# A change to a kernel

A Trainium2 kernel in Tile. Each change is traced through the code before it is run; then its result is given, and at the end why.

## The inputs

From the reference program:

~~~python
D_MODEL = 1024
BATCH = 1
SEQ = 256
DEPTH = 2
GRID_W = 64
ROPE_THETA = 500000.0
Q_BLOCK = 128
A_HEADS = 4
A_HEAD_DIM = 64
A_ROT = A_HEAD_DIM // 4
A_Q = A_HEADS * 2 * A_HEAD_DIM
A_K = A_HEADS * 2 * A_HEAD_DIM
A_V = A_HEADS * 2 * A_HEAD_DIM
B_HEADS = 8
B_NOPE = 64
B_ROPE = 32
B_V = 64
B_Q_RANK = 256
B_KV_RANK = 128
C_HEADS = 16
C_HEAD_DIM = 64
C_WIDTH = C_HEADS * C_HEAD_DIM
NA_ROWS = 8
NA_COLS = 16
N_GROUPS = 4
EXPERTS_PER_GROUP = 8
N_EXPERTS = N_GROUPS * EXPERTS_PER_GROUP
TOP_K = 2
D_EXPERT = 512
MOE_BLOCK = 128
DN_ALPHA = (2 * DEPTH) ** 0.25
DN_BETA = (8 * DEPTH) ** -0.25
LN_EPS = 1e-5
RMS_EPS = 1e-6
EVEN_IN = A_Q + A_K + A_V + B_Q_RANK + B_KV_RANK + B_ROPE
EVEN_SPLITS = (A_Q, A_Q + A_K, A_Q + A_K + A_V, A_Q + A_K + A_V + B_Q_RANK,
               A_Q + A_K + A_V + B_Q_RANK + B_KV_RANK)
EVEN_OUT = A_HEADS * 2 * A_HEAD_DIM + B_HEADS * B_V
N_EVEN = (DEPTH + 1) // 2
N_ODD = DEPTH // 2
DEPTH_2 = 1
D_MIX = D_MODEL
D_LRU = D_MIX // 2
def setup_inputs(seed=0):
    out = dict(first_inputs(seed))
    for name, value in second_inputs(seed + 1).items():
        if name != "x":
            out[name + "_2"] = value
    return out
def setup_inputs(seed=0):
    import zlib
    import numpy as np
    out = dict(_drawn_inputs(seed))
    spreads = {}
    factors = {'even_lam_k2': 3.211,
     'even_subln_g': 5.215,
     'even_q_norm_g': 8.0,
     'even_kv_norm_g': 8.0,
     'odd_rel_bias': 23.407,
     'b_router_group': 4.393,
     'b_router_expert': 6.351,
     'lru_gate_a_b_2': 31.081,
     'lru_gate_x_b_2': 8.0,
     'ret_norm_gain_2': 3.044,
     'ffn_conv_b_2': 4.514,
     'lru_norm_gain_2': 2.892,
     'norm2_gain_2': 3.235}
    for name, (base, spread) in spreads.items():
        noise = np.random.default_rng([zlib.crc32(name.encode()), seed]).standard_normal(out[name].shape)
        drawn = base * np.exp(spread * noise) if base else spread * noise
        out[name] = __import__('jax').numpy.asarray(drawn.astype(out[name].dtype))
    for name, factor in factors.items():
        out[name] = (out[name] * factor).astype(out[name].dtype)
    return out
~~~

## The kernel

This version passes the check below. Parts that the changes do not touch are left out, as marked.

~~~python
import math
from contextlib import ExitStack
import numpy as np
import concourse.bass as bass
import concourse.tile as tile
from concourse import mybir
from concourse.bass import ds
from concourse._compat import with_exitstack
F32 = mybir.dt.float32
F32R = mybir.dt.float32r
BF = mybir.dt.bfloat16
I32 = mybir.dt.int32
# ... lines 13 to 37 left out
for _n, _w in (("cw", 16), ("cb", 4), ("ba", 4), ("bx", 4), ("lam", 4), ("lg", 4), ("rg", 4),
# ... lines 39 to 43 left out
ROWS = ["ln1_g0", "ln1_b0", "ln2_g0", "ln2_b0", "ln1_g1", "ln1_b1", "ln2_g1", "ln2_b1", "n1", "n2", "fin"]
@with_exitstack
def two_blocks(ctx, tc, I, out, dbg=None):
    nc = tc.nc
    PSUM = bass.MemoryType.PSUM
    ctx.enter_context(tc.manual_schedule())
    keep = ctx.enter_context(tc.tile_pool(name="keep", bufs=1))
    ringp = ctx.enter_context(tc.tile_pool(name="ring", bufs=NSLOT))
    tiny = ctx.enter_context(tc.tile_pool(name="tiny", bufs=2))
    ca = keep.tile([128, CA_W], F32, name="ca")
    rows = keep.tile([128, 256], F32, name="rows")
    res = keep.tile([128, 2, 1024], F32, name="res")
    ttp = ctx.enter_context(tc.tile_pool(name="tt", bufs=1))
    def fresh():
        nonlocal thi, tlo
        t = ttp.tile([128, 4096], F32R, tag="tt", name="tokT")
# ... lines 60 to 71 left out
    def flat(n, i=None):
        a = I[n] if i is None else I[n][i]
        w = a.shape[1]
# ... lines 75 to 83 left out
    def expert_chunks(l):
        wg, wu, wd = I["w_gate"], I["w_up"], I["w_down"]
        for e in range(NE):
            for s in range(2):
                g = wg[l, e].rearrange("(p k) f -> p k f", k=8)[:, 4 * s:4 * s + 4, :]
                u = wu[l, e].rearrange("(p k) f -> p k f", k=8)[:, 4 * s:4 * s + 4, :]
                ix["gu", l, e, s] = add_chunk((slice(0, 2048), "p (k f) -> p k f", g),
# ... lines 91 to 110 left out
    for i in range(6):
        ix["up", 2 * i] = flat("up", 2 * i)
        ix["down", i] = flat("down", i)
        ix["up", 2 * i + 1] = flat("up", 2 * i + 1)
    ring = {}
    state = {"next": 0, "hold": 0, "tt": None, "last": 0}
    def issue(into=None):
# ... lines 118 to 122 left out
        for sl, pat, src in chunks[k]:
            d = t[:, sl]
            if pat:
                d = d.rearrange(pat, f=src.shape[2])
            nc.sync.dma_start(d, src)
        ring[k] = t
    def borrow(last):
        state["tt"], state["last"] = state["next"], last
        issue(ttp.tile([128, 4096], F32, tag="tt", name="ttr"))
# ... lines 132 to 151 left out
    def view(t, o, shape):
        n = 1
        for s in shape:
            n *= s
        a = t[:, o:o + n]
        if len(shape) == 2:
            a = a.rearrange("p (a b) -> p a b", b=shape[1])
        elif len(shape) == 3:
            a = a.rearrange("p (a b c) -> p a b c", b=shape[1], c=shape[2])
        return a
    def dump(name, ap):
        if dbg is not None and name in dbg:
# ... lines 164 to 168 left out
    def split(hi, lo, src):
        nc.scalar.activation(hi, src, AF.Copy)
        nc.vector.tensor_tensor(lo, src, hi.bitcast(F32), op=OP.subtract)
    def rstd_of(pool, ss, n, mean, eps, post=1.0, name="rstd"):
        v = pool.tile([128, n], F32, name=name + "v")
        nc.vector.tensor_scalar(v, ss, mean / post ** 2, eps / post ** 2, op0=OP.mult, op1=OP.add)
        r = pool.tile([128, n], F32, name=name)
        h = nhalf[:, :n] if n <= 4 else nhalf[:, 0:1].to_broadcast([128, n])
        nc.gpsimd.tensor_tensor(r, v, h, op=OP.pow)
        return r
    def cut(a, h):
        if isinstance(a, list):
            return a[h].rearrange("p (k q) -> p k q", q=128)
        if len(a.shape) == 3:
            return a[:, 4 * h:4 * h + 4, :]
        return a[:, h * 512:(h + 1) * 512].rearrange("p (k q) -> p k q", q=128)
    def nat(a, h):
# ... lines 186 to 195 stand in the diff
                                 start=True, stop=True)
            nc.scalar.activation(cut(dst, h), p.rearrange("p a (k q) -> p (a k) q", q=128), AF.Copy)
    def keep_warm(o, n, t):
        for _ in range(n):
            nc.tensor.matmul(o, ident, t, start=True, stop=True)
# ... lines 201 to 218 stand in the diff
            split(thi[:, g * 4:g * 4 + 4, c * 128:(c + 1) * 128],
                  tlo[:, g * 4:g * 4 + 4, c * 128:(c + 1) * 128], p)
            if g == 0 and between:
                r = between()
        return r
    class Pieces:
        def __init__(self, pool, order, nb, first=(), ahead=None):
            self.pool, self.ready, self.todo, self.nb = pool, [], list(order), nb
            self.n, self.first = 0, list(first)
            self.fill(ahead)
        def buf(self):
            if self.first:
                t = self.first.pop(0)
# ... lines 232 to 274 left out
    def form1(P, outs, W=None, lead=0, between=None):
        def mm(kt, c, w):
            s = slice(c * 128, c * 128 + 128)
            mm3(outs[c], thi[:, kt, s], tlo[:, kt, s], *w, kt == 0, kt == 7)
        ws = [P.next(False) for _ in range(lead)]
        for c in range(2):
            for kt in range(lead):
                mm(kt, c, ws[kt])
            if c == 0 and between:
                between()
        P.fill()
        for kt in range(8):
            if kt >= lead:
                w = P.next()
                for c in range(2):
                    mm(kt, c, w)
            if W:
                W.tick()
    def form2(P, o, W=None):
        for q in range(2):
            hi, lo = P.next()
# ... lines 296 to 301 left out
    def form_out(P, outs, rows, first, last, W=None):
        def mm(c, k, h, w):
            s = slice(c * 128, c * 128 + 128)
            mm3(outs[c][h], rows[k][0][:, s], rows[k][1][:, s], *w, first and k == 0, last and k == 3)
        order = [(k, h) for k in range(4) for h in range(2)]
        held = min(4, P.nb - 1) if last else 0
        for k, h in order[:8 - held]:
            w = P.next()
# ... lines 310 to 313 left out
        w = [P.next(False) for _ in range(held)]
# ... lines 315 to 319 left out
    def add_norm(outs, scale, us, g, b, junk, R):
# ... lines 321 to 325 left out
        def add(c):
            for h in range(2):
                r = res[:, c, h * 512:(h + 1) * 512]
                v.scalar_tensor_tensor(r, r, scale, outs[c][h], op0=OP.mult, op1=OP.add, accum_out=sums[:, c, h:h + 1])
        def centre(c):
            v.tensor_scalar(nmu[:, c:c + 1], sums[:, c, 0:1], sums[:, c, 1:2], -1.0 / 1024, op0=OP.add, op1=OP.mult)
            nc.scalar.activation(junk, res[:, c, :], AF.Square, bias=nmu[:, c:c + 1], accum_out=ss[:, c:c + 1])
            v.scalar_tensor_tensor(us[c], res[:, c, :], nmu[:, c:c + 1], g, op0=OP.add, op1=OP.mult)
            rs[c] = rstd_of(tiny, ss[:, c:c + 1], 1, 1.0 / 1024, LN_EPS, name=f"lnr{c}")
        def fin(c):
            v.scalar_tensor_tensor(res[:, c, :], us[c], rs[c], b, op0=OP.mult, op1=OP.add)
# ... lines 337 to 345 left out
        for _ in range(R.LEAD):
            next(t[0])
        for _ in t[0]:
            next(t[1])
        for _ in t[1]:
            pass
    def acc_norm(outs, us, g, b, junk, mid):
# ... lines 353 to 376 left out
        def fin(c):
            for h in range(2):
                v.scalar_tensor_tensor(cut(res[:, c, :], h), cut(us[c], h), R[c], cut(b, h), op0=OP.mult, op1=OP.add)
# ... lines 380 to 389 left out
    def rms_norm(c, g, u):
        ss = tiny.tile([128, 1], F32, name="rss")
        nc.scalar.activation(u[:, c, :], res[:, c, :], AF.Square, accum_out=ss)
# ... lines 393 to 395 left out
        for h in range(2):
            nc.vector.scalar_tensor_tensor(cut(u[:, c, :], h), cut(res[:, c, :], h), r, cut(g, h), op0=OP.mult, op1=OP.mult)
        yield
    RB = {}
    def router_bias(l, bank):
        wr = cav("wr").rearrange("p (l k f) -> p l k f", l=2, k=8)[:, l]
        p = bank([36], "rbp")
        for k in range(8):
            nc.tensor.matmul(p[0:36, 0:1], wr[:, k, :], cav("lb")[:, l * 8 + k:l * 8 + k + 1], start=k == 0, stop=k == 7)
        t = tiny.tile([36, 1], F32, name="rbc", bufs=1)
        nc.vector.tensor_copy(t, p[0:36, 0:1])
        yield
        p = bank([36], "rbp")
        nc.tensor.matmul(p, t.to_broadcast([36, 128]), ident[0:36, 0:36], start=True, stop=True)
        RB[l] = tiny.tile([128, 36], F32, name=f"rtb{l}", bufs=1)
        nc.vector.tensor_tensor(RB[l], p, cav("br").rearrange("p (l f) -> p l f", l=2)[:, l], op=OP.add)
        yield
    class Route:
# ... lines 414 to 421 left out
        def logits(self, c, u):
# ... lines 423 to 430 left out
            if c == 0:
                self.spare = self.bank([256], "wup")
            keep_warm(self.spare, 1, rows)
            for k in range(8):
                nc.tensor.matmul(o, x[k // 4][:, k % 4, :], self.wr[:, k, :], start=k == 0, stop=k == 7)
            if c:
                keep_warm(self.spare, 8, rows)
# ... lines 438 to 483 left out
                nc.scalar.activation(W[:, c], self.E[:, c], AF.Exp, bias=nm[:, c])
            for c in range(2):
                v.tensor_tensor_reduce(out=W[:, c], in0=W[:, c], in1=self.A[:, c], scale=1.0, scalar=0.0,
                                       op0=OP.mult, op1=OP.add, accum_out=den[:, c])
            v.tensor_tensor(den, den, sg, op=OP.mult)
            v.reciprocal(den, den)
            for c in range(2):
                v.tensor_scalar(W[:, c], W[:, c], den[:, c], None, op0=OP.mult)
            return W
    trib = keep.tile([128, 128], BF, name="trib")
    onesb = keep.tile([128, 1], BF, name="onesb")
    lneps = keep.tile([128, 1], F32, name="lneps")
    nc.vector.memset(lneps, LN_EPS)
# ... lines 497 to 505 stand in the diff
            for a, i in (("x", 0), ("w", 0), ("x", 1), ("w", 1), ("x", 2), ("x", 3), ("w", 2), ("w", 3)):
                if a == "x":
                    nc.sync.dma_start(xT[:, 2 * i:2 * i + 2, :], I["xT"][:, 2 * i:2 * i + 2, :])
                else:
                    nc.sync.dma_start(t[:, 832 * i:832 * i + 832], I["ev_in4"][:, 832 * i:832 * i + 832])
            ce = pool.tile([128, CE_W], F32, name="ce")
            def cev(n):
                o, w = CE[n]
                return ce[:, o:o + w]
            sa, sb, sc = scratch("sa"), scratch("sb"), scratch("sc")
            so = scratch("so", F32R)
            wb = piece_bufs(1, "wbe")
            issue()
# ... lines 519 to 523 left out
            nc.sync.dma_start(rows, I["rows"])
# ... lines 525 to 537 left out
            P = Pieces(wb + [pool.tile([128, 2, 512], F32R, name="wb4")], whole(ix["ev", 3], 416) + whole(ix["ev", 0]) + whole(ix["ev", 1]) + whole(ix["ev", 2])
                       + whole(ix["evo", 1]) + whole(ix["evo", 0]), 5, ahead=0)
            for i in range(4):
                split(thi[:, 2 * i:2 * i + 2], tlo[:, 2 * i:2 * i + 2], xT[:, 2 * i:2 * i + 2])
                P.fill(min(2 * i + 2, 4))
            for c in range(2):
                nc.sync.dma_start(res[:, c, :], I["x"][c * 128:(c + 1) * 128, :])
            W = Weave()
# ... lines 546 to 556 left out
            def rope(dst, src, tab, nh, half, c):
# ... lines 558 to 562 left out
                nc.vector.tensor_tensor(a, src, C, op=OP.mult)
                nc.vector.tensor_tensor(b, src, S, op=OP.mult)
                nc.vector.tensor_tensor(dst[:, :, 0:half], a[:, :, 0:half], b[:, :, half:], op=OP.add)
                nc.vector.tensor_tensor(dst[:, :, half:], a[:, :, half:], b[:, :, 0:half], op=OP.add)
            ta = cev("ropea").rearrange("p (c s d) -> p c s d", c=2, s=2)
            tb = cev("ropeb").rearrange("p (c s d) -> p c s d", c=2, s=2)
            def qk_evac(j, c, o):
                src = o.rearrange("p (h d) -> p h d", d=64)
                dst = qk_tok[:, j, c, :].rearrange("p (h d) -> p h d", d=64)
                nc.scalar.activation(dst[:, :, 16:], src[:, :, 16:], AF.Copy)
                rope(dst[:, :, 0:16], src[:, :, 0:16], ta, 8, 8, c)
# ... lines 574 to 765 left out
            gb = view(sa, 0, [2, 1024])
            put(37, load_row, "ln1_g0", gb[:, 0, :])
            put(37, load_row, "ln1_b0", gb[:, 1, :])
# ... lines 769 to 772 left out
            rb = router_bias(0, bank)
            for t in (38, 40):
                put(t, next, rb)
            o = [bank([416], "hl") for _ in range(2)]
            form1(P, o, W)
            l_norm(o)
            for j in range(2):
                o = [bank([512], "hq") for _ in range(2)]
                form1(P, o, W)
                for c in range(2):
                    qk_evac(j, c, o[c])
            o = [bank([512], "hv") for _ in range(2)]
            form1(P, o, W)
            nc.scalar.activation(v_d[:, 0, :], o[0], AF.Copy)
            nc.vector.tensor_copy(v_d[:, 1, :], o[1])
            mo = [[bank([512], "mo") for _ in range(2)] for _ in range(2)]
            form_out(P, mo, rows_of(lhi, llo, 0), True, False, W)
            W.flush()
            issue()
            nc.vector.tensor_copy(trib, cav("tri"))
            nc.vector.tensor_copy(onesb, cav("ones"))
            form_out(P, mo, rows_of(thi, tlo, 0), False, True)
            add_norm(mo, ALPHA, [sa[:, 1024 * c:1024 * c + 1024] for c in (2, 3)], gb[:, 0, :], gb[:, 1, :],
                     ce.bitcast(BF)[:, 0:1024], R)
            for _ in range(2):
                issue()
            borrow(ix["dn", 0, NE - 4])
            dump("x1_0", res)
            return R
    R = even()
    if dbg is not None and "x1_0" in dbg:
        return
# ... lines 805 to 824 stand in the diff
            cnt = pool.tile([128, 1], F32, name="cnt")
            cnti = pool.tile([128, 1], I32, name="cnti")
            posT = pool.tile([32, 256], BF, name="posT")
            identa = pool.tile([128, 128], F32, name="identa")
            selb = pool.tile([32, 32], BF, name="selb")
            def gates():
                W = G["w"] = R.gates()
                v.scalar_tensor_tensor(over, pos, float(CAP) + 0.5, W, op0=OP.is_gt, op1=OP.mult)
                v.tensor_copy(cnti, cnt)
# ... lines 834 to 844 stand in the diff
                t = G[g] = pool.tile([128, 2, 2, 64], F32, name="oneh")
                for c in range(2):
                    v.tensor_tensor(t[:, c], pos[:, c, 2 * g:2 * g + 2, None].to_broadcast([128, 2, 64]),
# ... lines 848 to 862 stand in the diff
                                         start=c == 0, stop=c == 1)
                    if k == 2:
                        yield
                d = xg[:, u * 4:(u + 1) * 4]
                if u:
                    nc.scalar.activation(d, p, AF.Copy)
                else:
# ... lines 870 to 881 stand in the diff
                    for k in range(4):
                        kt = half * 4 + k
                        for j in range(2):
                            nc.tensor.matmul(gu[j * 64:(j + 1) * 64], xg[:, kt, s], t[:, :, k, j * 256:(j + 1) * 256],
# ... lines 886 to 892 stand in the diff
                        scatter(e // 2 - 1, 0)
                h = pool.tile([128, 256], F32, name="h", bufs=1)
                nc.scalar.activation(h, gu[:, 0, :], AF.Silu)
# ... lines 896 to 902 stand in the diff
                t = pool.tile([128, 256], F32, name="pm")
                v.tensor_scalar(t, p, cav("slot"), WS.pop(g), op0=OP.is_equal, op1=OP.mult)
# ... lines 905 to 917 stand in the diff
                        nc.tensor.matmul(y[c * 64:(c + 1) * 64], hT[:, k % 2, (k // 2) * 64:(k // 2) * 64 + 64],
                                         t[:, k, c * 512:(c + 1) * 512], start=k == 0, stop=k == 3)
                done(ix["dn", l, e])
                for c in range(2):
                    d = ys[e % 2 * 64:e % 2 * 64 + 64, c, :]
                    if c == e % 2:
                        nc.scalar.activation(d, y[c * 64:(c + 1) * 64], AF.Copy)
                    else:
                        v.tensor_copy(d, y[c * 64:(c + 1) * 64])
            def scatter(g, m):
                for c in range(2):
                    nc.tensor.matmul(acc[m][c], PM[g][:, m * 128:(m + 1) * 128], ys[:, c, :], start=g == 0, stop=g == NE // 2 - 1)
            def overflow():
                f = ttp.tile([128, 4096], F32, tag="tt", name="ovf")
                ox = f[:, 0:1024].rearrange("p (k q) -> p k q", k=8)
                ow = f[:, 1024:1536]
# ... lines 934 to 941 stand in the diff
                    for c in range(2):
                        for g in range(2):
                            for k in range(4):
                                nc.tensor.transpose(p4[:, k, :], res[:, c, (g * 4 + k) * 128:(g * 4 + k + 1) * 128], ident)
                            v.tensor_copy(ox[:, g * 4:g * 4 + 4], p4)
                        with tc.For_i(0, NE, 1) as e:
                            wg = I["w_gate"][l][ds(e, 1)].rearrange("o (p k) f -> (o p) k f", k=8)
                            wu = I["w_up"][l][ds(e, 1)].rearrange("o (p k) f -> (o p) k f", k=8)
                            wd = I["w_down"][l][ds(e, 1)].rearrange("o (k p) f -> (o p) k f", p=128)
                            v.tensor_copy(oc, over[:, c, ds(e, 1)])
                            for fh in range(2):
                                fs = slice(fh * 256, fh * 256 + 256)
                                for k in range(8):
                                    nc.gpsimd.dma_start(ow[:, 0:256], wg[:, k, fs])
                                    nc.gpsimd.dma_start(ow[:, 256:512], wu[:, k, fs])
                                    nc.tensor.matmul(gu, ox[:, k, :], ow,
                                                     start=k == 0, stop=k == 7)
                                nc.scalar.activation(oh[:, fs], gu[:, 0:256], AF.Silu)
                                v.tensor_tensor(oh[:, fs], oh[:, fs], gu[:, 256:512], op=OP.mult)
                            v.tensor_scalar(oh, oh, oc, None, op0=OP.mult)
                            for k in range(4):
                                nc.tensor.transpose(p4[:, k, :], oh[:, k * 128:(k + 1) * 128], ident)
                            v.tensor_copy(hT, p)
                            for dh in range(2):
                                for k in range(4):
                                    nc.gpsimd.dma_start(ow, wd[:, k, dh * 512:(dh + 1) * 512])
                                    nc.tensor.matmul(acc[c][dh], hT[:, k * 128:(k + 1) * 128], ow, start=False, stop=False)
# ... lines 969 to 975 stand in the diff
                                         G[0][:, c].rearrange("p a b -> p (a b)"), start=c == 0, stop=c == 1)
                if i:
                    nc.scalar.activation(xg[:, 2:4], p, AF.Copy)
                else:
                    v.tensor_copy(xg[:, 0:2], p)
            for e in range(NE):
                g = e // 2
                if e == NE - 4:
                    state["hold"] = 1
                elif e == NE - 1 - (keep_slots - 2) // 3:
                    state["hold"] += keep_slots - 1
                if e % 2 and e + 1 < NE:
                    onehot(g + 1)
                gate_up(e)
                f = iter(())
                if e == 0:
                    places()
                elif e == NE - 2:
                    f = rows_in((bname, lb), *([("n1", u1)] * l))
                    next(f)
                elif e % 2 and e < NE - 1:
                    if e == NE - 3:
# ... lines 998 to 1004 stand in the diff
                    next(f)
                if e and e % 2 == 0:
                    scatter(g - 1, 1)
                d = down(e)
                next(d)
                next(f, None)
                if e % 2 == 0:
                    slot_weights(g)
# ... lines 1013 to 1019 stand in the diff
                        for c in range(2):
                            nc.tensor.matmul(acc[m][c], identa, nat(res[:, m, :], c), start=False, stop=False)
                next(d, None)
            fresh()
# ... lines 1024 to 1030 stand in the diff
                if l:
                    next(n[0])
                yield
                if l:
# ... lines 1035 to 1041 stand in the diff
                acc_norm(acc, [u0, u1], lg, lb, junk, tokens0())
                ctx[2].fill(2)
            else:
# ... lines 1045 to 1051 stand in the diff
                    next(n[1])
            return ctx
    def pre_odd(s1):
        s2 = scratch("o2", F32R)
        wb = piece_bufs(1, "wbo")
        order = whole(ix["odv", 0]) + whole(ix["odv", 1])
        for i in range(16):
            k, o = _qk_at(i)
            order += [(ix["odq", k], o + 512 * j, 512, i == 15 and j == 1) for j in range(2)]
        return s1, s2, Pieces(wb, order + whole(ix["odo", 0]) + whole(ix["odo", 1]), 5, ahead=1)
    N = moe(0, R, "ln2_g0", "ln2_b0", 3, pre_odd)
    dump("x2_0", res)
    if dbg is not None and "x2_0" in dbg:
        return
# ... lines 1066 to 1075 stand in the diff
            ohi, olo = view(s2, 0, [8, 256]), view(s2, 2048, [8, 256])
            nc.gpsimd.memset(s1[:, 2048:3072], 0.0)
            load_row("ln1_g1", s1[:, 3072:4096])
            W = Weave()
            mask = pool.tile([128, 2, 40], BF, name="mask")
            v.tensor_copy(mask, cav("mask").rearrange("p (a b) -> p a b", a=2))
            idb = pool.tile([128, 128], BF, name="idb")
            v.tensor_copy(idb, ident)
            QK, S, SM, PT = {}, {}, {}, {}
            def scores(i):
                q = QK.pop(i)
                b = [bank([2, 160], "sc") for _ in range(2)]
                for c in range(2):
                    for hh in range(2):
# ... lines 1090 to 1137 left out
                                         start=kc == 0, stop=kc == 1)
                hi, lo = (t[:, i, :].rearrange("p (r c q) -> p c r q", r=4, c=2) for t in (ohi, olo))
                split(hi, lo, o.rearrange("p (c r q) -> p c r q", c=2, r=4))
            for i in range(8):
                t = 21 + 4 * i
                W.put(t, scores, i)
                for hh in range(2):
                    h = 2 * i + hh
                    W.put(t, biased, h)
                    W.put(t + 1, exps, h)
                    W.put(t + 2, divide, h)
                    W.put(t + 4, pT, h)
                W.put(t + 6, outp, i)
# ... lines 1151 to 1157 stand in the diff
                q = pool.tile([128, 2, 256], F32, tag="qk", name="qk", bufs=2)
                o = bank([256], "qp")
                form2(P, o, W)
                nc.scalar.activation(q[:, 0].rearrange("p (c r q) -> p c r q", c=2, r=4),
                                     o.rearrange("p (r c q) -> p c r q", r=4, c=2), AF.Copy, scale=0.125)
                o = bank([256], "kp")
                form2(P, o, W)
                v.tensor_copy(q[:, 1], o)
                QK[i] = q
            mo = [[bank([512], "mo") for _ in range(2)] for _ in range(2)]
            form_out(P, mo, rows_of(ohi, olo, 0), True, False, W)
# ... lines 1169 to 1175 stand in the diff
            for _ in range(3):
                issue()
            dump("x1_1", res)
            return R
    R = odd(*N)
    if dbg is not None and "x1_1" in dbg:
        return
    def pre_mixer2(m1):
        wb = piece_bufs(2, "wb2")
        m = [scratch("m0"), m1, scratch("m2"), scratch("m3"), scratch("m4", F32R)]
        order = [x for i in (4, 0, 2, 3, 1, 5) for x in whole(ix["in2", i])]
        order += [x for i in range(2) for x in whole(ix["out2", i])]
        for p in range(25):
            if p < 24:
                order += whole(ix["up", p // 2])[4 * (p % 2):4 * (p % 2) + 4]
            if p:
                i = (p - 1) % 4
                order += whole(ix["down", (p - 1) // 4])[2 * i:2 * i + 2]
        P = Pieces(wb, order, 7, ahead=1)
        return {"m": m, "P": P, "u": view(m[3], 2048, [2, 1024])}
    N = moe(1, R, "ln2_g1", "ln2_b1", 7, pre_mixer2)
    dump("x2_1", res)
    if dbg is not None and "x2_1" in dbg:
# ... lines 1199 to 1208 stand in the diff
                o, w = CS[n]
                return cs[:, o:o + w]
            xpad = view(s[0], 0, [4, 259])
            xc = view(s[0], 1036, [4, 256])
            gl = view(s[0], 2060, [4, 256])
            ta, th, tx, av = (view(s[1], 1024 * i, [4, 256]) for i in range(4))
            qr, kr = (view(s[2], 1024 * i, [4, 256]) for i in range(2))
            vv = view(s[2], 2048, [2, 512])
            gs = view(s[2], 3072, [2, 512])
            g = s[3][:, 0:1024]
            u = view(s[3], 2048, [2, 1024])
            def c4(name):
                return pool.tile([128, 4], F32, name=name)
# ... lines 1222 to 1250 left out
            W = Weave()
# ... lines 1252 to 1296 left out
            def lru_y(i):
                v.scalar_tensor_tensor(th[:, i, :], th[:, i, :], csv("lg")[:, i:i + 1], YR["b"], op0=OP.mult, op1=OP.mult)
# ... lines 1299 to 1311 left out
            def scores(h):
                o = bank([384], "st")
# ... lines 1314 to 1317 left out
            def ret_out(h):
                if not oo:
                    oo.extend(bank([4, 128], "oo") for _ in range(2))
# ... lines 1321 to 1340 left out
                v.tensor_tensor(yt[:, c, :], oc[:, c].rearrange("p h e -> p (h e)"), gs[:, c, :], op=OP.mult)
            def ret_T(i):
                p = bank([2, 256], "yT")
                for k in range(2):
                    for c in range(2):
                        nc.tensor.transpose(p[:, k, c * 128:(c + 1) * 128], yt[:, c, (2 * i + k) * 128:(2 * i + k + 1) * 128], ident)
                for k in range(2):
                    h = 2 * i + k
                    rg = csv("rg")[:, h:h + 1]
                    nc.scalar.activation(thi[:, 4 + h, :], p[:, k, :], AF.Copy, scale=rg)
                    v.scalar_tensor_tensor(tlo[:, 4 + h, :], p[:, k, :], rg, thi[:, 4 + h, :].bitcast(F32),
                                           op0=OP.mult, op1=OP.subtract)
            P.fill(4)
# ... lines 1354 to 1360 stand in the diff
                put(13 + 3 * i, lru_gate, i)
                put(15 + 3 * i, lru_a, i)
                put(31 + i, lru_scan, i)
                put(36 + 2 * i, lru_z, i)
                put(46 + i // 2, lru_y, i)
            for i in range(2):
                put(19 + 6 * i, lru_sq, i)
                put(21 + 6 * i, lru_in, i)
            put(29, lru_sqrt)
            put(44, lru_ss)
            put(45, lru_rb)
            for n in range(8):
                put(20 + 2 * n, rot, n)
# ... lines 1374 to 1385 left out
            for i in range(4):
                o = bank([256], "xl")
                form2(P, o, W)
                lru_conv(i, o)
            for n in range(8):
                o = bank([256], "qk")
                form2(P, o, W)
                raw[n] = rawb[n % 4]
                nc.scalar.activation(raw[n], o, AF.Copy)
            for i in range(4):
                o = bank([256], "gl")
                form2(P, o, W)
                nc.scalar.activation(gl[:, i, :], o, AF.Gelu_apprx_tanh)
            o = [bank([512], "gp") for _ in range(2)]
            form1(P, o, W)
            for c in range(2):
                nc.scalar.activation(gs[:, c, :], o[c], AF.Silu)
            wo = [[bank([512], "wo") for _ in range(2)] for _ in range(2)]
            form_out(P, wo, rows_of(yhi, ylo, 0), True, False, W)
            W.flush()
            form_out(P, wo, rows_of(thi, tlo, 1), False, True)
            ss = pool.tile([128, 2, 2], F32, name="hss")
            junk = s[3][:, 1024:1536]
            def add(c, h):
                r = res[:, c, h * 512:(h + 1) * 512]
                v.tensor_tensor(r, r, wo[c][h], op=OP.add)
                nc.scalar.activation(junk, r, AF.Square, scale=1.0 / 32, accum_out=ss[:, c, h:h + 1])
            def spread(c):
                r = pool.tile([128, 1], F32, name=f"hr{c}")
                nc.gpsimd.tensor_scalar(r, ss[:, c, 0:1], ss[:, c, 1:2], RMS_EPS, op0=OP.add, op1=OP.add)
                nc.gpsimd.tensor_tensor(r, r, nhalf[:, 0:1], op=OP.pow)
                d = pool.tile([128, 128], F32, name=f"hd{c}")
                nc.scalar.activation(d, ident, AF.Copy, scale=r)
                return d
            def gained(c):
                v.tensor_tensor(u[:, c, :], res[:, c, :], g, op=OP.mult)
            warm = bank([256], "wup")
            add(0, 0)
            add(0, 1)
            gained(0)
            d = spread(0)
# ... lines 1427 to 1456 stand in the diff
                    v.scalar_tensor_tensor(a[:, 1:256], o[:, 0:255], fw[:, j, p, 1:2], a[:, 1:256], op0=OP.mult, op1=OP.add)
                    v.scalar_tensor_tensor(a[:, 2:256], o[:, 0:254], fw[:, j, p, 0:1], a[:, 2:256], op0=OP.mult, op1=OP.add)
                    t.append(a)
                nc.scalar.activation(t[0], t[0], AF.Gelu_apprx_tanh)
                v.tensor_tensor(t[0], t[0], t[1], op=OP.mult)
                hi = pool.tile([128, 256], F32R, name="mhi", bufs=2)
                lo = pool.tile([128, 256], F32R, name="mlo", bufs=2)
                split(hi, lo, t[0])
                M[p] = (hi, lo)
            def dn(p):
                hi, lo = M.pop(p)
                for h in range(2):
                    wh, wl = P.next()
                    for c in range(2):
                        s = slice(c * 128, c * 128 + 128)
                        mm3(acc[c][h], hi[:, s], lo[:, s], wh, wl, p == 0, p == 23)
            for p in range(25):
                if p < 24:
                    up(p)
# ... lines 1476 to 1479 left out
            for c in range(2):
                for h in range(2):
                    r = res[:, c, h * 512:(h + 1) * 512]
                    v.tensor_tensor(r, r, acc[c][h], op=OP.add)
                nc.scalar.activation(junk, res[:, c, :], AF.Square, accum_out=ss[:, c:c + 1])
                r = rstd_of(pool, ss[:, c:c + 1], 1, 1.0 / 1024, RMS_EPS, name=f"fr{c}")
                v.scalar_tensor_tensor(res[:, c, :], res[:, c, :], r, fing, op0=OP.mult, op1=OP.mult)
                nc.sync.dma_start(out[c * 128:(c + 1) * 128, :], res[:, c, :])
    csb = ring[ix["cs"]]
    with tc.tile_pool(name="blk2", bufs=1) as pool2:
# ... lines 1490 to 1498 left out
def layout(v):
    f = np.float32
    A = {}
    def ch1(w):
        k, m = w.shape
        return np.ascontiguousarray(w.reshape(8, 128, m // 512, 512).transpose(2, 1, 0, 3)).reshape(m // 512, 128, 4096)
    def ch2(w):
        k, m = w.shape
# ... lines 1507 to 1531 left out
    A["up"] = np.ascontiguousarray(w.transpose(3, 1, 4, 2, 0, 5)).reshape(12, 128, 4096)
# ... lines 1533 to 1576 left out
    A["rows"] = R
# ... lines 1578 to 1583 left out
    rb = v["odd_rel_bias"][0]
    b = np.where(ok[None], rb[:, np.broadcast_to(ro, ok.shape), np.clip(co, 0, 30)], np.float32(0)).reshape(16, 128, 192)
# ... lines 1586 to 1595 left out
    for n, k in (("cb", "lru_conv_b_2"), ("ba", "lru_gate_a_b_2"), ("bx", "lru_gate_x_b_2"), ("lam", "lru_lambda_2"),
                 ("lg", "lru_norm_gain_2"), ("rg", "ret_norm_gain_2")):
# ... lines 1598 to 1610 left out
    lg = np.log1p(-np.exp2(-5.0 - np.arange(4)))
# ... lines 1612 to 1614 left out
    for h in range(4):
        d[:, h, 0:256] = np.where(ii >= jj, np.exp(np.maximum(ii - jj, 0) * lg[h]), 0)
# ... lines 1617 to 1620 left out
def kernel(**inputs):
# ... lines 1622 to 1625 left out
    I = {k: nc.dram_tensor(k, a.shape, mybir.dt.from_np(a.dtype), kind="ExternalInput").ap() for k, a in arrays.items()}
# ... lines 1627 to 1631 left out
~~~

## The check

Each version is built for the chip and then run in the instruction-level simulator with its race detector on. The run must end, and the outputs must be finite and agree with the reference within bounds. A version can fail by a data race, a semaphore race, a deadlock, NaN or inf, wrong values, a read of memory that it has not written, or a refusal by the build. The simulator fills memory that was never written with NaN and refuses most reads of bytes that still belong to an earlier tile. Tile gives a tile its slot at its first write; tiles of one tag take their slots in the order in which the code first writes them, while other ready work may be reordered; a deadlock over slots is found when the kernel is built.

## Change 1, to the kernel above

~~~diff
--- before.py
+++ after.py
@@ -186,10 +186,13 @@
         if len(a.shape) == 2:
             a = a.rearrange("p (k q) -> p k q", k=8)
         return a[:, :, 64 * h:64 * h + 64].rearrange("p k q -> p q k")
-    def bcast_row(ps_pool, name, dst):
+    psum = ctx.enter_context(tc.tile_pool(name="psum", bufs=8, space=PSUM))
+    def bank(shape, name, of=None):
+        return psum.tile([128] + shape, F32, tag="b", name=name)
+    def bcast_row(name, dst, of=range(8)):
         r = ROWS.index(name)
         for h in range(2):
-            p = ps_pool.tile([128, 2, 256], F32, tag="b", name="bcp")
+            p = bank([2, 256], "bcp", of)
             for q in range(2):
                 k = r * 4 + h * 2 + q
                 nc.tensor.matmul(p[:, q, :], ident[:, k:k + 1].to_broadcast([128, 128]), rows,
@@ -201,18 +204,18 @@
     def load_row(name, dst):
         r = ROWS.index(name)
         nc.sync.dma_start(dst, I["gains"][r:r + 1, :].partition_broadcast(128))
-    def to_T(ps_pool, src, c):
+    def to_T(src, c, of=range(8)):
         for g in range(2):
-            p = ps_pool.tile([128, 4, 128], F32, tag="b", name="ttp")
+            p = bank([4, 128], "ttp", of)
             for k in range(4):
                 kt = g * 4 + k
                 nc.tensor.transpose(p[:, k, :], src[:, kt * 128:(kt + 1) * 128], ident)
             split(thi[:, g * 4:g * 4 + 4, c * 128:(c + 1) * 128],
                   tlo[:, g * 4:g * 4 + 4, c * 128:(c + 1) * 128], p)
-    def to_T_scaled(ps_pool, src, d, c, between=None):
+    def to_T_scaled(src, d, c, between=None, of=range(8)):
         r = None
         for g in range(2):
-            p = ps_pool.tile([128, 4, 128], F32, tag="b", name="ttp")
+            p = bank([4, 128], "ttp", of)
             for k in range(4):
                 kt = g * 4 + k
                 nc.tensor.matmul(p[:, k, :], src[:, kt * 128:(kt + 1) * 128], d, start=True, stop=True)
@@ -497,9 +500,6 @@
     def even():
         with ExitStack() as st:
             pool = st.enter_context(tc.tile_pool(name="ev", bufs=1))
-            ps = st.enter_context(tc.tile_pool(name="evps", bufs=8, space=PSUM))
-            def bank(shape, name):
-                return ps.tile([128] + shape, F32, tag="b", name=name)
             xT = res.rearrange("p c (k q) -> p (c k) q", q=256)
             t = ringp.tile([128, 4096], F32, tag="r", name="r0")
             ring[ix["ev", 3]], state["next"] = t, 1
@@ -805,20 +805,17 @@
     def moe(l, R, gname, bname, keep_slots, pre):
         with ExitStack() as st:
             pool = st.enter_context(tc.tile_pool(name=f"mo{l}", bufs=1))
-            accp = st.enter_context(tc.tile_pool(name=f"acc{l}", bufs=1, space=PSUM))
-            ps = st.enter_context(tc.tile_pool(name=f"mps{l}", bufs=2, space=PSUM))
-            def bank(shape, name, tag="b", bufs=2):
-                return ps.tile([128] + shape, F32, tag=tag, name=name, bufs=bufs)
+            B, GU, Y = (4, 5), (6,), (7,)
             v = nc.vector
             A = R.A
-            pp = bank([3, 32], "posp", "y", 1)
+            pp = bank([3, 32], "posp", Y)
             ones = onesb.to_broadcast([128, 128])
             nc.tensor.matmul(pp[:, 0], trib, A[:, 0], start=True, stop=True)
             nc.tensor.matmul(pp[:, 1], ones, A[:, 0], start=True, stop=False)
             nc.tensor.matmul(pp[:, 1], trib, A[:, 1], start=False, stop=True)
             nc.tensor.matmul(pp[:, 2], ones, A[:, 0], start=True, stop=False)
             nc.tensor.matmul(pp[:, 2], ones, A[:, 1], start=False, stop=True)
-            keep_warm(bank([256], "wup", "gu", 1), 2, rows)
+            keep_warm(bank([256], "wup", GU), 2, rows)
             pos = pool.tile([128, 2, 32], F32, name="pos")
             v.scalar_tensor_tensor(pos, pp[:, 0:2], 1.0, A, op0=OP.add, op1=OP.mult)
             over = pool.tile([128, 2, 32], F32, name="over")
@@ -834,11 +831,11 @@
                 nc.gpsimd.tensor_scalar(identa, ident, ALPHA, None, op0=OP.mult)
             def places():
                 v.tensor_copy(selb, ident[0:32, 0:32])
-                p = bank([2, 128], "ptp")
+                p = bank([2, 128], "ptp", B)
                 for c in range(2):
                     nc.tensor.transpose(p[0:32, c, :], pos[:, c, :], ident)
                 v.tensor_copy(posT, p[0:32].rearrange("p a b -> p (a b)"))
-            acc = [[accp.tile([128, 512], F32, name=f"acc{m}{c}") for c in range(2)] for m in range(2)]
+            acc = [[bank([512], f"acc{m}{c}", (2 * m + c,)) for c in range(2)] for m in range(2)]
             WS, G = {}, {}
             xg = pool.tile([128, 8, 128], F32, name="xg")
             def onehot(g):
@@ -848,15 +845,15 @@
                                     cav("iota")[:, None, :].to_broadcast([128, 2, 64]), op=OP.is_equal)
             def slot_weights(g):
                 t = G.pop(g)
-                w = bank([1], "wsp")
+                w = bank([1], "wsp", B)
                 for j in range(2):
                     for c in range(2):
                         nc.tensor.matmul(w[j * 64:(j + 1) * 64], t[:, c, j], G["w"][:, c, 2 * g + j:2 * g + j + 1],
                                          start=c == 0, stop=c == 1)
                 WS[g] = pool.tile([128, 1], F32, name="wslot", bufs=2)
                 v.tensor_copy(WS[g], w)
-            def gather(g, u, tag="b"):
-                p = bank([4, 128], "gap", tag, 2 if tag == "b" else 1)
+            def gather(g, u, of=B):
+                p = bank([4, 128], "gap", of)
                 for k in range(4):
                     for c in range(2):
                         nc.tensor.matmul(p[:, k, :], res[:, c, (u * 4 + k) * 128:(u * 4 + k + 1) * 128], G[g][:, c].rearrange("p a b -> p (a b)"),
@@ -870,12 +867,12 @@
                     v.tensor_copy(d, p)
             def rows_in(*a):
                 for x in a:
-                    bcast_row(ps, *x)
+                    bcast_row(*x, B)
                 yield
             H, PM = {}, {}
             ys = pool.tile([128, 2, 512], F32, name="ys")
             def gate_up(e):
-                gu = bank([2, 256], "gu", "gu", 1)
+                gu = bank([2, 256], "gu", GU)
                 s = slice(e % 2 * 64, e % 2 * 64 + 64)
                 for half in range(2):
                     t = ring[ix["gu", l, e, half]].rearrange("p (m k f) -> p m k f", m=2, k=4)
@@ -886,7 +883,7 @@
                                              start=kt == 0, stop=kt == 7)
                     done(ix["gu", l, e, half])
                     if half == 0 and e == 0:
-                        for _ in gather(0, 1, "y"):
+                        for _ in gather(0, 1, Y):
                             pass
                         gates()
                     if half == 0 and e > 0 and e % 2 == 0:
@@ -896,7 +893,7 @@
                 v.tensor_tensor(h, h, gu[:, 1, :], op=OP.mult)
                 H[e] = h
             def place(g):
-                p = bank([256], "plp")
+                p = bank([256], "plp", B)
                 for j in range(2):
                     k = 2 * g + j
                     nc.tensor.matmul(p[j * 64:(j + 1) * 64], selb[:, k:k + 1].to_broadcast([32, 64]), posT, start=True, stop=True)
@@ -905,13 +902,13 @@
                 PM[g] = t
             def down(e):
                 h = H.pop(e)
-                p = bank([2, 128], "hTp")
+                p = bank([2, 128], "hTp", B)
                 for i in range(2):
                     nc.tensor.transpose(p[:, i, :], h[:, i * 128:(i + 1) * 128], ident)
                 hT = pool.tile([128, 2, 128], F32, name="hT", bufs=1)
                 nc.scalar.activation(hT, p, AF.Copy)
                 yield
-                y = bank([512], "y", "y", 1)
+                y = bank([512], "y", Y)
                 t = ring[ix["dn", l, e]].rearrange("p (k f) -> p k f", k=4)
                 for k in range(4):
                     for c in range(2):
@@ -934,8 +931,8 @@
                 oh = f[:, 1536:2048]
                 oc = pool.tile([128, 1], F32, name="oc")
                 hT = f[:, 2048:2560]
-                gu = bank([512], "gu", "gu", 1)
-                p = bank([512], "ovt")
+                gu = bank([512], "gu", GU)
+                p = bank([512], "ovt", B)
                 p4 = p.rearrange("p (k q) -> p k q", k=4)
                 n = nc.values_load(cnti[0:1, 0:1], min_val=0, max_val=256)
                 with tc.If(n > CAP):
@@ -969,7 +966,7 @@
             onehot(0)
             v.tensor_reduce(cnt, pp[:, 2], axis=AX.X, op=OP.max)
             for i in range(2):
-                p = bank([2, 128], "gap")
+                p = bank([2, 128], "gap", B)
                 for k in (2 * i, 2 * i + 1):
                     for c in range(2):
                         nc.tensor.matmul(p[:, k % 2, :], res[:, c, k * 128:(k + 1) * 128],
@@ -998,7 +995,7 @@
                         overflow()
                         lns = scratch(f"ln{l}")
                         u0, u1, lg, lb = (lns[:, 1024 * i:1024 * i + 1024] for i in range(4))
-                        bcast_row(ps, gname, lg)
+                        bcast_row(gname, lg, B)
                     for _ in gather(g + 1, 0):
                         pass
                     f = gather(g + 1, 1)
@@ -1013,7 +1010,7 @@
                     place(g)
                 if l == 0 and e in (8, 9):
                     if e == 8:
-                        rb = router_bias(1, bank)
+                        rb = router_bias(1, lambda *a: bank(*a, B))
                     next(rb)
                 if e == 6:
                     for m in range(2):
@@ -1024,7 +1021,7 @@
             ctx = pre(lns)
             for m in range(2):
                 scatter(NE // 2 - 1, m)
-            spare = bank([512], "wup", "gu", 1)
+            spare = bank([512], "wup", GU)
             keep_warm(spare, 7 if l else 3, lb[:, 0:512])
             junk = xg[:, 0:4, :]
             def tokens0():
@@ -1035,7 +1032,7 @@
                     next(n[0])
                     next(n[0])
                 else:
-                    to_T(ps, res[:, 0, :], 0)
+                    to_T(res[:, 0, :], 0, B)
                     keep_warm(spare, 2, lb[:, 0:512])
                 yield
             if l == 0:
@@ -1045,7 +1042,7 @@
                 U = ctx["u"]
                 n = [rms_norm(c, u1, U) for c in range(2)]
                 acc_norm(acc, [u0, U[:, 1, :]], lg, lb, junk, tokens0())
-                to_T(ps, U[:, 0, :], 0)
+                to_T(U[:, 0, :], 0, B)
                 keep_warm(spare, 2, lb[:, 0:512])
                 ctx["P"].fill(2)
                 for _ in range(3):
@@ -1066,10 +1063,7 @@
     def odd(s1, s2, P):
         with ExitStack() as st:
             pool = st.enter_context(tc.tile_pool(name="od", bufs=1))
-            ps = st.enter_context(tc.tile_pool(name="odps", bufs=8, space=PSUM))
             v = nc.vector
-            def bank(shape, name):
-                return ps.tile([128] + shape, F32, tag="b", name=name)
             P.pool.append(pool.tile([128, 2, 512], F32R, name="wb4"))
             V = view(s1, 0, [2, 1024])
             PB = [[view(s1, 2048 + 512 * i + 256 * c, [4, 64]) for c in range(2)] for i in range(2)]
@@ -1151,7 +1145,7 @@
             R = Route(1, bank, lambda: pool.tile([128, 2, 256], F32, tag="pTs", name="xT", bufs=2))
             for hf in range(2):
                 o = [bank([512], "vp") for _ in range(2)]
-                form1(P, o, W, 0 if hf else 2, lambda: None if hf else to_T(ps, res[:, 1, :], 1))
+                form1(P, o, W, 0 if hf else 2, lambda: None if hf else to_T(res[:, 1, :], 1))
                 for c in range(2):
                     nc.scalar.activation(V[:, c, hf * 512:(hf + 1) * 512], o[c], AF.Copy)
             for i in range(8):
@@ -1169,7 +1163,7 @@
             W.flush()
             borrow(ix["dn", 1, NE - 4])
             gb = view(s1, 2048, [2, 1024])
-            bcast_row(ps, "ln1_b1", gb[:, 0, :])
+            bcast_row("ln1_b1", gb[:, 0, :])
             form_out(P, mo, rows_of(ohi, olo, 1), False, True)
             junk = pool.tile([128, 1024], BF, tag="qk", name="junk", bufs=2)
             add_norm(mo, ALPHA, [s1[:, 1024 * c:1024 * c + 1024] for c in range(2)], gb[:, 1, :], gb[:, 0, :], junk, R)
@@ -1199,10 +1193,7 @@
         return
     def mixer2(pool):
         with ExitStack() as st:
-            ps = st.enter_context(tc.tile_pool(name="m2ps", bufs=8, space=PSUM))
             v = nc.vector
-            def bank(shape, name):
-                return ps.tile([128] + shape, F32, tag="b", name=name)
             s, P = N["m"], N["P"]
             cs = csb
             def csv(n):
@@ -1354,7 +1345,7 @@
             put = W.put
             put(2, softplus)
             o = [bank([512], "vp") for _ in range(2)]
-            form1(P, o, W, 4, lambda: to_T(ps, u[:, 1, :], 1))
+            form1(P, o, W, 4, lambda: to_T(u[:, 1, :], 1))
             for c in range(2):
                 nc.scalar.activation(vv[:, c, :], o[c], AF.Copy)
             for i in range(4):
@@ -1427,30 +1418,28 @@
             add(1, 0)
             add(1, 1)
             gained(1)
-            d = to_T_scaled(ps, u[:, 0, :], d, 0, lambda: spread(1))
+            d = to_T_scaled(u[:, 0, :], d, 0, lambda: spread(1))
             dump("h2", res)
             keep_warm(warm, 1, rc)
-            to_T_scaled(ps, u[:, 1, :], d, 1)
+            to_T_scaled(u[:, 1, :], d, 1)
             keep_warm(warm, 2, rc)
             P.fill()
             for _ in range(5):
                 issue()
     def ffn(pool):
         with ExitStack() as st:
-            accp = st.enter_context(tc.tile_pool(name="fa", bufs=1, space=PSUM))
-            ps = st.enter_context(tc.tile_pool(name="fps", bufs=4, space=PSUM))
             v = nc.vector
             P = N["P"]
             o, w = CS["fw"]
             fw = csb[:, o:o + w].rearrange("p (s i k) -> p s i k", s=2, k=3)
             o, w = CS["fb"]
             fb = csb[:, o:o + w].rearrange("p (s i) -> p s i", s=2)
-            acc = [[accp.tile([128, 512], F32, name=f"fa{c}{h}") for h in range(2)] for c in range(2)]
+            acc = [[bank([512], f"fa{c}{h}", (2 * c + h,)) for h in range(2)] for c in range(2)]
             M = {}
             def up(p):
                 t = []
                 for j in range(2):
-                    o = ps.tile([128, 256], F32, tag="b", name="up")
+                    o = bank([256], "up", (4, 5, 6, 7))
                     form2(P, o)
                     a = pool.tile([128, 256], F32, name=f"fc{j}", bufs=2)
                     nc.scalar.activation(a, o, AF.Identity, scale=fw[:, j, p, 2:3], bias=fb[:, j, p:p + 1])
~~~

### Trace

1. Hunks in order.
   - `psum` with `bufs=8` is opened for the whole kernel. `bank(shape, name, of=None)` returns `psum.tile([128] + shape, F32, tag="b", name=name)`, and `of` is never used in its body.
   - `bcast_row`, `to_T` and `to_T_scaled` lose their pool argument.
   - `even`, `odd` and `mixer2` lose their pools of 8 and their local `bank`.
   - `moe` loses `accp` (4 banks) and `ps` (tag b 2, gu 1, y 1). Its tiles go through the common `bank` with B, GU, Y, the `acc` tiles with `(2 * m + c,)`.
   - `router_bias` receives a lambda.
   - `ffn` loses `fa` (4) and `fps` (4).

2. Names and arguments.
   - `rows_in` calls `bcast_row(*x, B)` with x = `(bname, lb)` or `("n1", u1)`, which gives name, dst, of.
   - `bcast_row(gname, lg, B)` and `to_T(res[:, 0, :], 0, B)` match the new signatures. `to_T_scaled(u[:, 0, :], d, 0, lambda: spread(1))` puts the lambda in `between`, as intended.
   - `router_bias` calls `bank([36], "rbp")` twice, and the lambda appends B. `gather(0, 1, Y)` reaches `bank([4, 128], "gap", of)`.
   - `ctx = pre(lns)` is local to `moe`, while `psum` was entered through the outer `ctx`.
   - Every printed use of the old `ps` is in a removed or rewritten line. Whether a left-out line still names `ps` cannot be seen.

3. Space. The largest tile is `[4, 128]`, `[2, 256]` or `[512]` in F32: 2048 bytes, one bank. Eight slots make 8 banks, exactly PSUM. All printed PSUM pools that stood beside this one are removed, so the build has room.

4. Does ignoring `of` make two live tiles share a bank? B, GU and Y are plain tuples with no effect. A slot passes on only after the old tile's accessors release it, so two live tiles keep distinct banks. The Trainium skill's PSUM page says that a matmul with `first_mm` clears the written bits of its whole bank over the quadrants it writes. That would wreck `acc` only if another tile shared its bank during the accumulation, and a live `acc` keeps its own.

5. Can the live tiles exceed eight in `moe`? Early part: `pp` is written first and last read by `v.tensor_reduce(cnt, pp[:, 2], ...)`. "wup" is written by PE only. The two "gap" tiles of the prologue are copied out at once. At e = 0 come gu and the "gap" of `gather(0, 1, Y)`, copied before gu's second half ends. `acc` has no write yet and so, although requested early, holds no slot. The count stays well below eight.

6. First writes of `acc`. At e = 2, half 0, `scatter(e // 2 - 1, 0)` is `scatter(0, 0)`, which writes `acc[0][0]` and `acc[0][1]` with `start=g == 0` true. Live besides them: gu of e = 2. After `gate_up(2)`, `scatter(g - 1, 1)` writes `acc[1][*]`. Five or fewer are live. At e = 6 the `identa` products use `start=False` on these same tiles, already started.

7. A middle trip, odd e = 5 (g = 2). gu is written and read by Silu and by the multiplication into `h`. `gather(3, 0)` writes and evacuates one gap. `f = gather(g + 1, 1)` runs to `if k == 2: yield`, leaving one gap open. `down(5)` writes hTp, copies it to `hT` and yields. `next(f, None)` finishes and copies the gap. Then y is written and copied out. The peak in code order is acc 4 + gap 1 + hTp 1 = 6, with gu possibly still being read: 7. Even trips add wsp and plp, each read straight after its matmuls, before y. The peak stays inside eight.

8. Trip e = NE - 3 = 29. `overflow()` requests gu and p. Inside the `If`, p4's transposes come first, then gu. With acc that is 6 live. Both are read inside the block, and `acc[c][dh]` is written with `start=False`. No extra slot is needed inside the loop beyond these two. The following `bcast_row(gname, lg, B)` uses two more one after the other, each emptied in turn.

9. Tail of `moe`. `spare` is open, acc is 4, and `to_T` makes two "ttp" tiles, each read by `split`: at most 7. acc ends in `acc_norm`. The next phase draws on the same tag, and its first tiles wait at most for reads and writes that are already earlier in code order.

10. Does the single tag itself deadlock? With a strict rotation over eight slots, the eighth tile after `acc[0][0]` would want a bank that is freed only in `acc_norm`, and the build would stop: about five tiles per expert, over some thirty experts. The scheduler's description is otherwise: slots are allocated from a free pool, or a wait is emitted. Four slots then stay with acc and the other four circulate. The rest are short-lived in code order (steps 5 to 9), so a free slot always comes from an earlier instruction. This rests on free-pool allocation and is the main doubt.

11. `ffn`. `up(0)` writes two "up" tiles and the activation reads each. `dn` writes four `acc` at p = 0 with `start` and holds them to the end. Four acc plus two to four "up" is at most eight. `up` tiles are read by `activation` and the two `scalar_tensor_tensor` lines before `M[p]` exists, so none waits on `acc`. The mixer's `warm` has its last use in `keep_warm(warm, 2, rc)` before these.

12. `even`, `odd` and `mixer2` already had eight slots under one tag "b", so their own counts do not change. At a boundary only tiles with finished code remain, and `R` holds `spare` no later than `logits` of c = 1.

13. Collisions between engines. When a bank passes from a tile read by ScalarE or VectorE to a new PE write, the release needs those reads done, so a wait stands there. "wup" tiles have PE writers only and pass to another PE write. The Trainium skill's TensorE page says MATMULs start and complete in program order, so the bank is written in turn. One residue: its PSUM page warns of two row tiles of one tiling mode on one bank, but the `keep_warm` operands printed use all 128 rows.

14. Unwritten data. Each read region is still written by the same matmuls as before: `p[0:32]` for posT, `p[0:36, 0:1]` for rbc, full partitions elsewhere. No read depends on which bank is chosen.

15. Weighing. No fault is established. The one serious candidate is a slot deadlock around `acc`, which would be met at build. The riskiest new access is the eighth tile after `acc[0][0]`, closed by the short lives of gu, gap, hTp and y (`nc.scalar.activation(hT, p, AF.Copy)` and its like) with allocation from free slots. A pass is expected, with deadlock as the alternative.

Verdict before the run: it passes the check (chance of passing: 69 in 100).

### Result

The version passed the check.

## Why change 1 passed

A near version deadlocked:

~~~text
DeadlockException: Deadlock detected!
Tile lvp_339 (needed by I-340, InstMatmult from kernel.py::658) is waiting for a slot of tag 'b2' of pool 'psum' (bufs=1); all of that tag's slots are held by hq_231.
If the tiles on a line above must be live at the same time, raise bufs= for their tag or give some of them another tag.
  line 1621, in kernel: with tile.TileContext(nc) as tc:
~~~

From that version to this one:

~~~diff
--- before.py
+++ after.py
@@ -187,11 +187,7 @@
             a = a.rearrange("p (k q) -> p k q", k=8)
         return a[:, :, 64 * h:64 * h + 64].rearrange("p k q -> p q k")
-    psum = ctx.enter_context(tc.tile_pool(name="psum", bufs=1, space=PSUM))
-    turn = {}
-    def bank(shape, name, of=range(8)):
-        of = tuple(of)
-        k = turn.get(of, 0)
-        turn[of] = k + 1
-        return psum.tile([128] + shape, F32, tag=f"b{of[k % len(of)]}", name=name)
+    psum = ctx.enter_context(tc.tile_pool(name="psum", bufs=8, space=PSUM))
+    def bank(shape, name, of=None):
+        return psum.tile([128] + shape, F32, tag="b", name=name)
     def bcast_row(name, dst, of=range(8)):
         r = ROWS.index(name)
~~~

The risk in merging all PSUM pools is a tile that needs a bank while every bank it may use is held by a tile whose reads come later. Here `bank` ignores `of` and returns `psum.tile([128] + shape, F32, tag="b", name=name)` from a pool with `bufs=8`, so any free bank serves any tile. Only tiles live at once count: in `moe` the four `acc` tiles stay, and gu, gap, hTp and y come and go in the other four; in `ffn` four `acc` tiles leave four for "up".

The near version had `bufs=1` and the tag `f"b{of[k % len(of)]}"`, where `k` counts the calls of `bank` with the same `of`. Each tile was tied to one bank by its turn, whether that bank was free or not. The message shows the result: lvp_339 waits for a slot of tag 'b2', "all of that tag's slots are held by hq_231". One holder was enough to block the build, whatever other banks were free. Likely the "hq" tile's release depended on work placed behind the matmul I-340; the message does not give that cycle, and the body of `l_norm` is left out.

The deciding rule, from the message, is that a tile can take only a slot of its own tag; the one tag with eight slots removes the binding.

On a chip. No chip run of this version is shown, and a pass in the simulator leaves that open.

The trace in hindsight. The forecast was right. Step 10 decided it: acc keeps four slots "and the other four circulate". The pass settles its doubt about free-pool allocation for this build. Step 12 dismissed `even` quickly, though the near version's message names lvp and hq tiles, and "hq" is requested there; its reason, eight slots under tag "b" in the removed pool too, does hold for the version that passed. The end of step 13, on row tiles, rested on the printed `keep_warm` operands only, and step 2 left unseen uses of `ps` open; the build's success answers the latter for code that was reached.

To carry over. When PSUM pools are merged, check whether a tile may take any free bank or is tied by its tag to one; with one slot per tag, follow each bank's holder to its last read or write before the next tile of that tag.
